# A change to a kernel

A Trainium2 kernel in raw Bass for eight cores. Each change is traced through the code before it is run; then its result is given, and at the end why.

## The inputs

From the reference program:

~~~python
D_MODEL = 2048
BATCH = 4
SEQ = 2048
DEPTH = 1
MEM_TOKENS = 256
ROPE_THETA = 10000.0
Q_BLOCK = 128
EPS = 1e-6
MLA_HEADS = 8
MLA_Q_RANK = 512
MLA_KV_RANK = 512
MLA_NOPE_DIM = 128
MLA_ROPE_DIM = 64
MLA_V_DIM = 128
DIFF_HEADS = 8
DIFF_HEAD_DIM = 64
DIFF_V_DIM = 2 * DIFF_HEAD_DIM
N_BRANCHES = 2
XATTN_HEADS = 4
XATTN_HEAD_DIM = 128
FFN_DIM = 5632
CONV_WIDTH = 3
IN_DIM = (MLA_Q_RANK + MLA_KV_RANK + MLA_ROPE_DIM + 2 * DIFF_HEADS * 2 * DIFF_HEAD_DIM
          + DIFF_HEADS * DIFF_V_DIM + N_BRANCHES * D_MODEL)
def setup_inputs(seed: int = 0) -> dict:
    key = jax.random.key(seed)
    ks = jax.random.split(key, 32)
    f32 = jnp.float32
    def dense(k, fan_in, fan_out):
        return jax.random.normal(k, (DEPTH, fan_in, fan_out), f32) * fan_in ** -0.5
    def gain(k, dim):
        return 1.0 + 0.02 * jax.random.normal(k, (DEPTH, dim), f32)
    x = jax.random.normal(ks[0], (BATCH, SEQ, D_MODEL), f32)
    mem = jax.random.normal(ks[1], (BATCH, MEM_TOKENS, D_MODEL), f32)
    positions = (jnp.arange(SEQ, dtype=jnp.int32)[None, :]
                 + jax.random.randint(ks[2], (BATCH, 1), 0, SEQ, dtype=jnp.int32))
    return {
        'x': x,
        'mem': mem,
        'positions': positions,
        'g_mix_norm': gain(ks[3], D_MODEL),
        'w_in': dense(ks[4], D_MODEL, IN_DIM),
        'g_q_norm': gain(ks[5], MLA_Q_RANK),
        'w_uq': dense(ks[6], MLA_Q_RANK, MLA_HEADS * (MLA_NOPE_DIM + MLA_ROPE_DIM)),
        'g_kv_norm': gain(ks[7], MLA_KV_RANK),
        'w_ukv': dense(ks[8], MLA_KV_RANK, MLA_HEADS * (MLA_NOPE_DIM + MLA_V_DIM)),
        'w_o_mla': dense(ks[9], MLA_HEADS * MLA_V_DIM, D_MODEL),
        'lambda_q1': 0.1 * jax.random.normal(ks[10], (DEPTH, DIFF_HEAD_DIM), f32),
        'lambda_k1': 0.1 * jax.random.normal(ks[11], (DEPTH, DIFF_HEAD_DIM), f32),
        'lambda_q2': 0.1 * jax.random.normal(ks[12], (DEPTH, DIFF_HEAD_DIM), f32),
        'lambda_k2': 0.1 * jax.random.normal(ks[13], (DEPTH, DIFF_HEAD_DIM), f32),
        'g_diff_sub': gain(ks[14], DIFF_V_DIM),
        'w_o_diff': dense(ks[15], DIFF_HEADS * DIFF_V_DIM, D_MODEL),
        'w_out': dense(ks[16], D_MODEL, D_MODEL),
        'g_cross_norm': gain(ks[17], D_MODEL),
        'g_mem_norm': gain(ks[18], D_MODEL),
        'w_cross_q': dense(ks[19], D_MODEL, XATTN_HEADS * XATTN_HEAD_DIM),
        'w_cross_kv': dense(ks[20], D_MODEL, 2 * XATTN_HEADS * XATTN_HEAD_DIM),
        'w_cross_o': dense(ks[21], XATTN_HEADS * XATTN_HEAD_DIM, D_MODEL),
        'g_ffn_norm': gain(ks[22], D_MODEL),
        'w_up': dense(ks[23], D_MODEL, 2 * FFN_DIM),
        'conv_w': jax.random.normal(ks[24], (DEPTH, CONV_WIDTH, 2 * FFN_DIM), f32) * CONV_WIDTH ** -0.5,
        'conv_b': 0.01 * jax.random.normal(ks[25], (DEPTH, 2 * FFN_DIM), f32),
        'w_down': dense(ks[26], FFN_DIM, D_MODEL),
        'g_final': 1.0 + 0.02 * jax.random.normal(ks[27], (D_MODEL,), f32),
    }
~~~

## The kernel

This version passes the check below. Parts that the changes do not touch are left out, as marked.

~~~python
import math
import numpy as np
import concourse.bass as bass
import concourse.mybir as mybir
from concourse.bass_utils import run_bass_kernel_spmd
F32 = mybir.dt.float32
BF16 = mybir.dt.bfloat16
I32 = mybir.dt.int32
AF = mybir.ActivationFunctionType
ALU = mybir.AluOpType
AX = mybir.AxisListType
D = 2048
KC = 16
T = 2048
Q = 1025
# ... lines 16 to 18 left out
UNITS = [u for h in range(8) for u in [("d", h, g, p) for g in range(3) for p in range(16)] +
# ... lines 20 to 35 left out
R_KPE, R_DK, R_DQ, R_QP = 0, 4, 36, 60
class Signal:
    def __init__(self, nc, name, known, step=1):
        self.sem, self.step, self.n = nc.alloc_semaphore(name), step, 0
        self.after, self.known = {}, known.get(name, {})
    def up(self, *event):
        self.n += self.step
        self.after[event] = self.n
        return self.step
    def at(self, *event):
        return self.known[event] if self.known else self.step
class Waits:
    def __init__(self, engine):
        self.engine, self.passed = engine, {}
    def wait_ge(self, sem, value):
        if self.passed.get(sem.name, 0) < value:
            self.engine.wait_ge(sem, value)
            self.passed[sem.name] = value
def down_calls(qd):
    if qd < 3:
        return [(j, g) for j in range(KC) for g in range(3)]
# ... lines 57 to 75 stand in the diff
def weight_blocks():
    blocks = [(("ckv", b), "w_in", 0, KC, C_CKV + b * 256, 256) for b in range(2)]
    blocks += [(("dva",), "w_in", 0, KC, C_DV, 512), (("dvb",), "w_in", 0, KC, C_DV + 512, 512)]
    blocks += [(("kpe",), "w_in", 0, KC, C_KPE, 64)]
    blocks += [(("dk", b), "w_in", 0, KC, C_DK + b * 256, 256) for b in range(4)]
    blocks += [(("dq", b), "w_in", 0, KC, C_DQ + b * 256, 256) for b in range(4)]
    blocks += [(("cq", b), "w_in", 0, KC, C_CQ + b * 256, 256) for b in range(2)]
# ... lines 83 to 86 left out
    for jb in range(8):
        for h in {3: (0, 1), 5: (2,), 6: (3,)}.get(jb, ()):
            blocks += [(("xkv", h), "w_cross_kv", 0, KC, h * 256, 256)]
        for br, (wo, c) in enumerate((("w_o_mla", C_GA), ("w_o_diff", C_GB))):
# ... lines 91 to 118 left out
def _program(known):
    nc = bass.Bass("TRN2", target_bir_lowering=False)
    def din(name, shape, dt=F32):
        return nc.dram_tensor(name, list(shape), dt, kind="ExternalInput").ap()
# ... lines 123 to 129 left out
    wflat = din("wflat", [sum(nk * n * 128 for _, _, _, nk, _, n in weight_blocks())])
    outT = nc.dram_tensor("outT", [D * Q], F32, kind="ExternalOutput").ap()
    signals = {}
    def signal(name, step=1):
        signals[name] = Signal(nc, name, known, step)
        return signals[name]
    MM = signal("psum_full")
    ACT = signal("act_written")
    DVE = signal("dve_written")
# ... lines 139 to 155 left out
    def at(offset, name, shape, dt):
        return nc.alloc_sbuf_tensor_at(name, list(shape), dt, offset=top + offset)
# ... lines 158 to 161 left out
    B = 2624
# ... lines 163 to 170 left out
    xst = [at(B + p, "xst%d" % i, [128, 4, 512], F32) for i, p in enumerate((86080, 94400, 102720, 111040, 195200))]
# ... lines 172 to 190 left out
    vxe = at(B + 203392, "vxe", [128, 512], F32)
    rstd_tok = at(B + 205440, "rstd_tok", [128, 16], F32)
    rstd_q = at(B + 206080, "rstd_q", [128, Q], F32)
    dqm = at(B + 32800, "dqm", [128, 8, 2, Q], BF16)
    ob, oa = dqm[:, :, 0, :], dqm[:, :, 1, :]
    n4_rstd = at(B + 136000, "n4_rstd", [128, 2, 384], F32)
    n4_sq = at(B + 139840, "n4_sq", [128, 2, 4, 384], BF16)
# ... lines 198 to 207 stand in the diff
    qp = at(B + 189152, "qp", [128, Q], BF16)
    wslm = at(B + 191232, "wslm", [128, 3, 1024], BF16)
    pT = at(B + 197376, "pT", [128, 4, 2, 384], BF16)
    dinv = at(B + 203520, "dinv", [128, 2, 3], F32)
    dss = at(B + 203584, "dss", [128, 3], F32)
    drs = at(B + 203648, "drs", [128, 3], F32)
    minv = at(B + 203712, "minv", [128, 3], F32)
# ... lines 215 to 254 left out
    ps = nc.alloc_psum_tensor("ps", [128, 8, 512], F32)
    def x_slot(blk, i):
        return ((0, 1, 2, 3), (4, 1, 2, 3), (4, 2, 3, 4), (3, 4, 3, 4))[blk][i]
    def xr(kc, c0=0, n=Q, k=1):
# ... lines 259 to 267 left out
    for name, _, _, nk, _, n in weight_blocks():
# ... lines 269 to 271 left out
        loads.append((name, place, nk, n, i[0] % slots, tile))
        i[0] += 1
        place += nk * n * 128
    def weights(name, nk, n):
        s, tile, _ = slot_of[name]
        return tile[:, s, 0:nk * n].rearrange("p (k n) -> p k n", k=nk)
    bank_of = {}
    with nc.Block() as block:
        @block.tensor
        def _(pe):
            pw = Waits(pe)
            emptied = {}
            turn = [0]
            def claim(bank):
                if bank in emptied:
                    by, event = emptied[bank]
                    pw.wait_ge(by.sem, by.at(*event))
                return bank
            def turn_of(banks):
                b = banks[turn[0] % len(banks)]
                turn[0] += 1
                return claim(b)
            def loaded(name):
                w = slot_of[name][2]
                pw.wait_ge(w.sem, w.at(*name))
            turns = []
            def rope_later(r, bank2, np_, n, t):
                while turns:
                    rope(*turns.pop(0))
                turns.append((r, bank2, np_, n, t))
            def rope_rest():
                while turns:
                    rope(*turns.pop(0))
            def rope(r, bank2, np_, n, t):
                claim(bank2)
                pw.wait_ge(ACT.sem, ACT.at("rope_in", r))
# ... lines 308 to 310 left out
                emptied[bank2] = (DVE, ("rope_sin", r))
            pw.wait_ge(DVE.sem, DVE.at("ones"))
            def h_at(kc, t0, n):
                return hA[:, kc, t0:t0 + n] if t0 < 1024 else hB[:, kc, t0 - 1024:t0 - 1024 + n]
            tiles = list(range(6))
            def ckv_tiles(blk, ccs, chunk_first=False):
                t0 = blk * 512
                for cc in ccs:
                    bank_of["ckv", blk, cc] = turn_of(tiles)
                    loaded(("ckv", cc // 2))
                order = [(kc, cc) for kc in range(KC) for cc in ccs] if chunk_first else [(kc, cc) for cc in ccs for kc in range(KC)]
                for kc, cc in order:
                    wv = weights(("ckv", cc // 2), KC, 256)
                    b = bank_of["ckv", blk, cc]
                    pw.wait_ge(DVE.sem, DVE.at("h", blk, kc))
                    m = pe.matmul(ps[:, b, 0:512], lhsT=wv[:, kc, cc % 2 * 128:cc % 2 * 128 + 128], rhs=h_at(kc, t0, 512),
                                  start=kc == 0, stop=kc == KC - 1)
                    if kc == KC - 1:
                        m.then_inc(MM.sem, MM.up("ckv", blk, cc))
                        emptied[b] = (DVE, ("ckvn", blk, cc))
            def x_sum(blk):
                claim(6)
                pw.wait_ge(DVE.sem, DVE.at("accb", blk))
                pe.matmul(ps[:, 6, 0:512], lhsT=ones[:, :], rhs=accb[:, blk % 2, :], start=True,
                          stop=True).then_inc(MM.sem, MM.up("x_sum", blk))
                emptied[6] = (DVE, ("vxe", blk))
            def ckv_sum(blk):
                claim(7)
                for cc in range(4):
                    pw.wait_ge(ACT.sem, ACT.at("ckv_sq", blk, cc))
                    m = pe.matmul(ps[:, 7, 0:512], lhsT=ones[:, :], rhs=ckv_sq[:, cc, :], start=cc == 0, stop=cc == 3)
                m.then_inc(MM.sem, MM.up("ckv_sum", blk))
                emptied[7] = (DVE, ("ckv_w", blk))
            def dv_tile(half, tc):
# ... lines 345 to 347 left out
                b = bank_of["dv", half, tc] = turn_of(tiles)
                for kc in range(KC):
                    pw.wait_ge(DVE.sem, DVE.at("h", tc // 4, kc))
# ... lines 351 to 353 left out
                emptied[b] = (ACT, ("dv", half, tc))
# ... lines 355 to 376 left out
            def roped(r, wname, w0, rows, c0, n, src):
                loaded(wname)
                wv = weights(wname, KC, 64 if rows == 64 else 256)
                b = bank_of["rope", r] = turn_of(tiles)
                for kc in range(KC):
                    m = pe.matmul(ps[0:rows, b, 0:n], lhsT=wv[:, kc, w0:w0 + rows], rhs=src(kc, c0, n), start=kc == 0,
                                  stop=kc == KC - 1)
                m.then_inc(MM.sem, MM.up("rope_full", r))
                emptied[b] = (DVE, ("rope_cos", r))
                rope_later(r, 6 + r % 2, rows, n, ropet)
            pw.wait_ge(CMAT.sem, CMAT.at("cmat"))
            for g, (c0, n) in enumerate(KG):
                roped(R_KPE + g, ("kpe",), 0, 64, c0, n, h_at)
            for h in range(8):
                for g, (c0, n) in enumerate(KG):
                    roped(R_DK + h * 4 + g, ("dk", h // 2), h % 2 * 128, 128, c0, n, h_at)
            pw.wait_ge(DVE.sem, DVE.at("h_halo"))
            for h in range(8):
                for g, (c0, n) in enumerate(QG):
# ... lines 396 to 398 left out
            for g, (c0, n) in enumerate(QA):
                for cc in range(4):
# ... lines 401 to 407 left out
                    emptied[b] = (DVE, ("cqn", g, cc))
                    if g and cc == 0 or g == 2 and cc == 3:
                        gi = g if cc else g - 1
                        ni = QA[gi][1]
                        b = bank_of["n4", gi] = turn_of(every)
                        for kc in range(4):
                            pw.wait_ge(ACT.sem, ACT.at("n4", "sq", gi, kc))
                            m = pe.matmul(ps[:, b, 0:ni], lhsT=ones[:, :], rhs=n4_sq[:, gi % 2, kc, 0:ni], start=kc == 0,
                                          stop=kc == 3)
                        m.then_inc(MM.sem, MM.up("n4", "sum", gi))
# ... lines 418 to 441 stand in the diff
                    r, n = R_QP + h * 3 + i, QA[i][1]
                    pw.wait_ge(ACT.sem, ACT.at("rope_in", r))
                    pe.matmul(ps[0:64, b, 0:n], lhsT=cmat[0:64, 0:64], rhs=qpa[0:64, 0:n], start=True,
                              stop=True).then_inc(MM.sem, MM.up("rope_turned", r))
                    emptied[b] = (DVE, ("rope_sin", r))
                elif what == "kn":
# ... lines 448 to 467 stand in the diff
                pw.wait_ge(DVE.sem, DVE.at("o", kind, h, g))
                at_col = 0
                for ci, (q0, qn_) in enumerate(chunks_of(g)):
                    skip = at_col - q0
                    m = pe.matmul(ps[:, b, at_col:q0 + qn_], lhsT=src[0:qn_, ci, :], rhs=cmat[0:qn_, 128 + skip:128 + qn_],
                                  start=True, stop=True)
                    at_col = q0 + qn_
                m.then_inc(MM.sem, MM.up("turned", kind, h, g))
                emptied[b] = (DVE, ("turned", kind, h, g))
            def s_unit(u):
                kind, h, g, p = UNITS[u]
                c0, n = QA[g]
                for a in range(2):
                    b = claim(u % 2 * 2 + a)
                    if kind == "d":
                        pw.wait_ge(POOL.sem, POOL.at("dqm_zero"))
                        pw.wait_ge(DVE.sem, DVE.at("rope", R_DQ + h * 3 + 2))
                        m = pe.matmul(ps[:, b, 0:n], lhsT=dk[:, h, p * 128:(p + 1) * 128], rhs=dqm[:, h, a, c0:c0 + n],
                                      start=True, stop=True)
# ... lines 487 to 493 stand in the diff
                                      start=False, stop=True)
                    emptied[b] = (ACT, ("exp", u))
                m.then_inc(MM.sem, MM.up("scores", u))
            def pv_unit(u):
                kind, h, g, p = UNITS[u]
                pw.wait_ge(ACT.sem, ACT.at("exp", u))
                for a in range(2):
                    if kind == "d":
# ... lines 502 to 515 stand in the diff
            s_unit(1)
            for u in range(len(UNITS)):
                if u + 2 < len(UNITS):
                    s_unit(u + 2)
                for step, *what in side[u]:
                    if step == "fill":
                        fill(*what)
                    elif step == "turned":
                        turned(*what)
                pv_unit(u)
            for step, *what in side[len(UNITS)]:
                turned(*what)
            def memory_kv(h):
# ... lines 529 to 531 left out
                for kc in range(KC):
                    pw.wait_ge(DVE.sem, DVE.at("memn", kc))
# ... lines 534 to 536 left out
                emptied[b] = (ACT, ("kx", h))
# ... lines 538 to 543 left out
                emptied[b] = (ACT, ("vx", h))
            for jb in range(8):
                if jb == 3:
                    b = bank_of["n6"] = turn_of(every)
                    pw.wait_ge(DVE.sem, DVE.at("macc"))
                    pe.matmul(ps[:, b, 0:256], lhsT=ones[:, :], rhs=maccb[:, :], start=True,
                              stop=True).then_inc(MM.sem, MM.up("n6", "sum"))
                    emptied[b] = (ACT, ("n6", "ln"))
                if jb > 3:
                    memory_kv(jb - 4)
                for br, src in enumerate((oa, ob)):
# ... lines 555 to 557 left out
                    for jl in range(2):
                        cs = slice(jl * 128, (jl + 1) * 128)
                        for g, (c0, n) in enumerate(QG):
# ... lines 561 to 565 left out
                            emptied[b] = (DVE, ("gate", jb, br, jl, g))
                            b = bank_of["y", jb, br, jl, g] = turn_of(every)
                            pw.wait_ge(DVE.sem, DVE.at("turned", "m", 7, g))
# ... lines 569 to 572 left out
                            emptied[b] = (DVE, ("y", jb, br, jl, g))
            for j in range(KC):
                loaded(("out", j // 2))
                wv = weights(("out", j // 2), KC, 256)
                for g, (c0, n) in enumerate(QG):
                    b = bank_of["out", j, g] = turn_of(every)
                    for kc in range(KC):
                        pw.wait_ge(DVE.sem, DVE.at("mt", kc // 2, kc % 2, g))
# ... lines 581 to 583 left out
                    emptied[b] = (DVE, ("out", j, g))
            def q_part(g, h, chunks):
# ... lines 586 to 589 left out
                for kc in chunks:
                    pw.wait_ge(ACT.sem, ACT.at("h2", kc))
                    m = pe.matmul(ps[:, b, 0:n], lhsT=wv[:, kc, h % 2 * 128:h % 2 * 128 + 128], rhs=h2[:, kc, c0:c0 + n],
                                  start=kc == 0, stop=kc == KC - 1)
                if chunks[-1] == KC - 1:
                    m.then_inc(MM.sem, MM.up("qx", g, h))
                    emptied[b] = (DVE, ("qx", g, h))
            for h in range(4):
                bank_of["qx", 0, h] = claim(4 + h)
                q_part(0, h, range(KC - 1))
            for g, (c0, n) in enumerate(QG):
                claim(g)
                pw.wait_ge(DVE.sem, DVE.at("acc5b"))
                pe.matmul(ps[:, g, 0:n], lhsT=ones[:, :], rhs=acc5b[:, c0:c0 + n], start=True,
                          stop=True).then_inc(MM.sem, MM.up("n5", "sum", g))
                emptied[g] = (ACT, ("n5", "ln", g))
# ... lines 606 to 608 left out
            def xo_pair(g, jp):
# ... lines 610 to 614 left out
                for a in range(2):
                    claim(b + a)
                    for kc in range(4):
                        pw.wait_ge(DVE.sem, DVE.at("oc", g, kc))
                        m = pe.matmul(ps[:, b + a, 0:n], lhsT=wv[:, kc, (2 * jp + a) * 128:(2 * jp + a + 1) * 128],
                                      rhs=oc[:, kc, c0:c0 + n], start=kc == 0, stop=kc == 3)
                    emptied[b + a] = (DVE, ("xo", g, jp))
                m.then_inc(MM.sem, MM.up("xo", g, jp))
            for g, (c0, n) in enumerate(QG):
                for h in range(4):
                    i = g * 4 + h
                    pw.wait_ge(ACT.sem, ACT.at("vx", 3))
                    for a in range(2):
                        claim(a)
                        pw.wait_ge(DVE.sem, DVE.at("qx", g, h))
# ... lines 630 to 641 left out
                    pw.wait_ge(ACT.sem, ACT.at("xexp", g, h))
# ... lines 643 to 652 left out
            def row_sums(nm, g, b, sq, n, squared):
                bank_of[nm, g] = b
                for kc in range(KC):
                    pw.wait_ge(ACT.sem, ACT.at(nm, "sq", g, squared(kc)))
# ... lines 657 to 659 left out
            for qd in range(NQ):
                for cl in range(CPQ):
                    jj = qd * CPQ + cl
                    for s in range(2):
                        loaded(("up", jj, s))
                        wv = weights(("up", jj, s), KC, 128)
                        for g, (c0, n) in enumerate(QG):
# ... lines 667 to 671 left out
                            for kc in range(KC):
                                by = DVE if kc % 4 == 3 else ACT
                                pw.wait_ge(by.sem, by.at("h3", g, kc))
                                m = pe.matmul(ps[:, b, 0:n], lhsT=wv[:, kc, :], rhs=h3[:, kc, c0:c0 + n],
                                              start=kc == 0, stop=kc == KC - 1)
                            m.then_inc(MM.sem, MM.up("up", jj, s, g))
                            emptied[b] = (DVE, ("up", jj, s, g))
                def down_part(j, g, chunks, qd=qd):
# ... lines 680 to 683 left out
                    for kc in chunks:
                        pw.wait_ge(DVE.sem, DVE.at("aT", qd * CPQ + kc))
# ... lines 686 to 703 left out
        def _(act):
# ... lines 705 to 793 left out
            for g, (c0, n) in enumerate(KG):
                rope_in(R_KPE + g, bank_of["rope", R_KPE + g], 64, n, ropet)
            for h in range(8):
                for g, (c0, n) in enumerate(KG):
                    rope_in(R_DK + h * 4 + g, bank_of["rope", R_DK + h * 4 + g], 128, n, ropet)
            for h in range(8):
                for g, (c0, n) in enumerate(QG):
                    rope_in(R_DQ + h * 3 + g, bank_of["rope", R_DQ + h * 3 + g], 128, n, ropet)
# ... lines 802 to 807 left out
            aw.wait_ge(DVE.sem, DVE.at("rope", R_DQ + 23))
            for g, (c0, n) in enumerate(QA):
# ... lines 810 to 823 left out
            def exp_unit(u):
                kind, h, g, p = UNITS[u]
                n = QA[g][1]
                aw.wait_ge(MM.sem, MM.at("scores", u))
                if u > 3:
                    aw.wait_ge(MM.sem, MM.at("pv", u - 4))
                act.activation(out=pT[:, u % 4, :, 0:n], in_=ps[:, u % 2 * 2:u % 2 * 2 + 2, 0:n], func=AF.Exp,
                               scale=float(64.0 ** -0.5 if kind == "d" else 192.0 ** -0.5)).then_inc(ACT.sem, ACT.up("exp", u))
            side = side_steps()
            exp_unit(0)
            for u in range(len(UNITS)):
# ... lines 835 to 842 stand in the diff
                            aw.wait_ge(MM.sem, MM.at("rope_turned", r - 1))
                        act.activation(out=qpa[0:64, 0:n], in_=ps[0:64, bank_of["qp", h, i], 0:n],
                                       func=AF.Copy).then_inc(ACT.sem, ACT.up("rope_in", r))
                    if step == "fin":
                        h, g = what
                        rows = chunks_of(g)[0][1]
                        aw.wait_ge(DVE.sem, DVE.at("d_sum", h, g))
                        act.activation(out=drs[0:rows, :], in_=dss[0:rows, :], func=AF.Ln, bias=cst[0:rows, CS_EPS2:CS_EPS2 + 1],
                                       scale=float(1.0 / (128.0 * (1.0 - LAM_INIT) ** 2))).then_inc(ACT.sem, ACT.up("d_ln", h, g))
                        aw.wait_ge(ACT.sem, ACT.at("d_ln", h, g))
                        act.activation(out=drs[0:rows, :], in_=drs[0:rows, :], func=AF.Exp,
                                       scale=-0.5).then_inc(ACT.sem, ACT.up("d_rstd", h, g))
            i = 0
            for jb in range(8):
# ... lines 857 to 875 left out
                for br in range(2):
                    for jl in range(2):
                        for g, (c0, n) in enumerate(QG):
# ... lines 879 to 889 left out
            for g, (c0, n) in enumerate(QG):
# ... lines 891 to 905 left out
            for g, (c0, n) in enumerate(QG):
# ... lines 907 to 939 left out
                aw.wait_ge(DVE.sem, DVE.at("up", jj, s, 2))
# ... lines 941 to 951 left out
            for g, (c0, n) in enumerate(QL):
# ... lines 953 to 964 left out
        def _(v):
            vw = Waits(v)
            def after(*event):
                vw.wait_ge(DVE.sem, DVE.at(*event))
            def tt(out, in0, in1, op, *event):
                v.tensor_tensor(out=out, in0=in0, in1=in1, op=op).then_inc(DVE.sem, DVE.up(*event))
            def tables(nm, pi_, r, m, i):
                vw.wait_ge(POS.sem, POS.at(nm))
                step = [0]
                def done(ins, *event):
                    step[0] += 1
                    ins.then_inc(DVE.sem, DVE.up(nm, *(event or (step[0],))))
# ... lines 977 to 993 left out
            def rope(r, b, b2, np_, n, cos_ap, sin_ap, t, out):
# ... lines 995 to 1035 left out
            def x_roots(blk):
# ... lines 1037 to 1039 left out
                v.tensor_scalar(out=vxe[:, :], in0=ps[:, 6, 0:512], scalar1=float(EPS / D), scalar2=float(EPS * EPS), op0=ALU.mult,
                                op1=ALU.add).then_inc(DVE.sem, DVE.up("vxe", blk))
# ... lines 1042 to 1045 left out
                for i in range(4):
                    tt(tokt[:, i, :], rstd_at(blk)[:, i * 128:(i + 1) * 128], cmat[:, 128:256], ALU.mult, "tokt", blk, i)
                after("tokt", blk, 3)
                v.reduce_sum(out=rstd_tok[:, blk * 4:blk * 4 + 4], in_=tokt[:, :, :],
                             axis=AX.X).then_inc(DVE.sem, DVE.up("rstd_tok", blk))
                if blk == 2:
                    v.tensor_copy(out=rstd_q[:, 1024:Q], in_=rstd_hi[:, 0:1]).then_inc(DVE.sem, DVE.up("rstd_halo"))
            def ckv_out(blk):
                vw.wait_ge(MM.sem, MM.at("ckv_sum", blk))
                after("vxe", blk)
                v.scalar_tensor_tensor(out=vxe[:, :], in0=ps[:, 7, 0:512], scalar=float(1.0 / 512), in1=vxe[:, :], op0=ALU.mult,
                                       op1=ALU.add).then_inc(DVE.sem, DVE.up("ckv_w", blk))
# ... lines 1058 to 1081 left out
            for i in range(2):
                tt(lamt[:, i * 64:(i + 1) * 64], lamv[:, i * 128:i * 128 + 64], lamv[:, i * 128 + 64:i * 128 + 128], ALU.mult,
                   "lam_mul", i)
            after("lam_mul", 1)
            v.reduce_sum(out=lamc[:, 2:3], in_=lamt[:, 0:64], axis=AX.X).then_inc(DVE.sem, DVE.up("lam_dot0"))
            v.reduce_sum(out=lamc[:, 3:4], in_=lamt[:, 64:128], axis=AX.X).then_inc(DVE.sem, DVE.up("lam_dots"))
            for i, (tab, rs, ready) in enumerate(((sin_lo, rstd_q, "sin"), (sin_hi, rstd_hi, "sin"), (cos_lo, rstd_q, "cos"),
                                                  (cos_hi, rstd_hi, "cos"))):
                vw.wait_ge(ACT.sem, ACT.at("rk", ready))
                tt(tab[:, :], tab[:, :], rs[:, :], ALU.mult, "fold", i)
            vw.wait_ge(ACT.sem, ACT.at("lam_exp"))
            tt(lamc[:, 0:1], lamc[:, 2:3], lamc[:, 3:4], ALU.subtract, "lam_diff")
            after("lam_diff")
            v.tensor_scalar(out=lamc[:, 0:1], in0=lamc[:, 0:1], scalar1=float(LAM_INIT), scalar2=None,
                            op0=ALU.add).then_inc(DVE.sem, DVE.up("lam"))
# ... lines 1097 to 1100 left out
            def key_tables(g, c0, n, rows):
                if g < 2:
                    return cos_lo[0:rows, c0:c0 + n], sin_lo[0:rows, c0:c0 + n]
                return cos_hi[0:rows, c0 - 1024:c0 - 1024 + n], sin_hi[0:rows, c0 - 1024:c0 - 1024 + n]
            for g, (c0, n) in enumerate(KG):
                rope(R_KPE + g, bank_of["rope", R_KPE + g], 6 + (R_KPE + g) % 2, 64, n, *key_tables(g, c0, n, 64), ropet,
                     kpe[0:64, c0:c0 + n])
            for h in range(8):
                for g, (c0, n) in enumerate(KG):
                    r = R_DK + h * 4 + g
                    rope(r, bank_of["rope", r], 6 + r % 2, 128, n, *key_tables(g, c0, n, 128), ropet, dk[:, h, c0:c0 + n])
            vw.wait_ge(MM.sem, MM.at("rope_full", R_DK + 31))
            for h in range(8):
                for g, (c0, n) in enumerate(QG):
                    r = R_DQ + h * 3 + g
                    rope(r, bank_of["rope", r], 6 + r % 2, 128, n, cos_lo[:, c0:c0 + n], sin_lo[:, c0:c0 + n], ropet,
                         (dqm[0:64, h, 0, c0:c0 + n], dqm[64:128, h, 1, c0:c0 + n]))
            for g, (c0, n) in enumerate(QA):
# ... lines 1119 to 1122 left out
                tt(w, ps[:, bank_of["n4", g], 0:n], rstd_q[:, c0:c0 + n], ALU.mult, "n4", "w", g)
                after("n4", "w", g)
                tt(w, w, rstd_q[:, c0:c0 + n], ALU.mult, "n4", "w2", g)
# ... lines 1126 to 1130 left out
            def fill(h, what, i):
                b = bank_of[what, h, i]
                if what == "qn":
                    c0, n = QA[i]
                    vw.wait_ge(MM.sem, MM.at("qn", h, i))
                    tt(qn[:, c0:c0 + n], ps[:, b, 0:n], rstd_q[:, c0:c0 + n], ALU.mult, "qn", h, i)
                elif what == "qp":
                    c0, n = QA[i]
                    r = R_QP + h * 3 + i
                    if r > R_QP:
                        after("rope", r - 1)
                    vw.wait_ge(ACT.sem, ACT.at("rope_in", r))
                    tt(qpt[0:64, 0, 0:n], ps[0:64, b, 0:n], cos_lo[0:64, c0:c0 + n], ALU.mult, "rope_cos", r)
                elif what == "turn":
                    c0, n = QA[i]
                    r = R_QP + h * 3 + i
                    vw.wait_ge(MM.sem, MM.at("rope_turned", r))
                    tt(qpt[0:64, 1, 0:n], ps[0:64, b, 0:n], sin_lo[0:64, c0:c0 + n], ALU.mult, "rope_sin", r)
                    after("rope_sin", r)
                    tt(qp[0:64, c0:c0 + n], qpt[0:64, 0, 0:n], qpt[0:64, 1, 0:n], ALU.add, "rope", r)
                elif what == "kn":
                    c0, n = KG[i]
                    vw.wait_ge(MM.sem, MM.at("kn", h, i))
                    v.tensor_copy(out=kn[:, c0:c0 + n], in_=ps[:, b, 0:n]).then_inc(DVE.sem, DVE.up("kn", h, i))
                else:
                    vw.wait_ge(MM.sem, MM.at("vm", h, i))
                    v.tensor_copy(out=vm[:, i * 4:(i + 1) * 4, 0:128],
                                  in_=ps[:, b, :].rearrange("p (a b) -> p a b", a=4)).then_inc(DVE.sem, DVE.up("vm", h, i))
# ... lines 1159 to 1184 stand in the diff
                if h + g:
# ... lines 1186 to 1192 stand in the diff
                i = h * 3 + g
                b = 4 + g % 2
                vw.wait_ge(MM.sem, MM.at("pv", u))
                v.reciprocal(out=minv[0:rows, :], in_=ps[0:rows, b, 128:389:130]).then_inc(DVE.sem, DVE.up("m_inv", h, g))
                after("m_inv", h, g)
                if i > 1:
                    vw.wait_ge(MM.sem, MM.at("turned", "m", (i - 2) // 3, (i - 2) % 3))
                for ci in range(3):
                    v.tensor_scalar(out=om[0:rows, i % 2, ci, :], in0=ps[0:rows, b, ci * 130:ci * 130 + 128],
                                    scalar1=minv[0:rows, ci:ci + 1], scalar2=None,
                                    op0=ALU.mult).then_inc(DVE.sem, DVE.up(*(("o_read", "m", h, g) if ci == 2 else
                                                                             ("om", h, g, ci))))
                DVE.after["o", "m", h, g] = DVE.n
            def turned(kind, h, g):
                c0, n = QA[g]
                b = bank_of["turned", kind, h, g]
                vw.wait_ge(MM.sem, MM.at("turned", kind, h, g))
                if kind == "d":
                    v.tensor_scalar(out=ob[:, h, c0:c0 + n], in0=ps[:, b, 0:n], scalar1=ccol(CS_GDIFF), scalar2=None,
                                    op0=ALU.mult).then_inc(DVE.sem, DVE.up("turned", kind, h, g))
                else:
                    v.tensor_copy(out=oa[:, h, c0:c0 + n], in_=ps[:, b, 0:n]).then_inc(DVE.sem, DVE.up("turned", kind, h, g))
            side = side_steps()
# ... lines 1216 to 1222 stand in the diff
                        turned(*what)
                if kind == "d" and p == 15:
                    o_diff(u, h, g)
                if kind == "m" and p == 7:
                    o_latent(u, h, g)
            for step, *what in side[len(UNITS)]:
                turned(*what)
            held = {}
            i = 0
            for jb in range(8):
                if jb == 2:
                    for a in range(2):
                        vw.wait_ge(ACT.sem, ACT.at("msq", a))
                        v.reduce_sum(out=(macc, macc2)[a][:, :], in_=msq[:, :, :].rearrange("p k t -> p t k"),
                                     axis=AX.X).then_inc(DVE.sem, DVE.up("msq_read", a))
                    after("msq_read", 1)
                    tt(maccb[:, :], macc[:, :], macc2[:, :], ALU.add, "macc")
# ... lines 1240 to 1244 left out
                for br in range(2):
                    for jl in range(2):
                        for g, (c0, n) in enumerate(QG):
# ... lines 1248 to 1251 left out
                            tt(sg[:, i % 2, 0:n], ps[:, bank_of["gate", jb, br, jl, g], 0:n], rstd_q[:, c0:c0 + n], ALU.mult,
# ... lines 1253 to 1265 left out
                            if br == 1:
                                after("y", jb, br, jl, g)
                                tt(mt[:, jb * 2 + jl, c0:c0 + n], mtmp[:, i % 2, 0:n], t1[:, jl, c0:c0 + n], ALU.add, "mt", jb,
# ... lines 1269 to 1271 left out
            def gather_squares(j):
# ... lines 1273 to 1277 left out
                elif j < KC - 1:
                    tt(acc5[:, :], acc5[:, :], sq5[:, j % 2, :], ALU.add, "acc5", j)
                else:
                    tt(acc5b[:, :], acc5[:, :], sq5[:, j % 2, :], ALU.add, "acc5b")
            for j in range(KC):
                vw.wait_ge(XRES[j // 4].sem, XRES[j // 4].at("xres"))
                for g, (c0, n) in enumerate(QG):
                    vw.wait_ge(MM.sem, MM.at("out", j, g))
                    tt(xr(j, c0, n), ps[:, bank_of["out", j, g], 0:n], xr(j, c0, n), ALU.add, "out", j, g)
# ... lines 1287 to 1290 left out
            def q_out(g, h):
# ... lines 1292 to 1294 left out
                tt(qx[:, h, c0:c0 + n], ps[:, bank_of["qx", g, h], 0:n], n5_rstd[:, c0:c0 + n], ALU.mult, "qx", g, h)
            def xo_add(g, jp):
# ... lines 1297 to 1299 left out
                tt(xr(2 * jp, c0, n, 2), ps[:, b:b + 2, 0:n], xr(2 * jp, c0, n, 2), ALU.add, "xo", g, jp)
# ... lines 1301 to 1307 left out
            for g, (c0, n) in enumerate(QG):
                for h in range(4):
# ... lines 1310 to 1316 left out
                    tt(oc[:, h, c0:c0 + n], ps[:, 2, 0:n], xinv[:, (g * 4 + h) % 2, 0:n], ALU.mult, "oc", g, h)
# ... lines 1318 to 1329 left out
            for qd in range(NQ):
                for cl in range(CPQ):
                    jj = qd * CPQ + cl
                    pb = jj % 2
                    for s in range(2):
# ... lines 1335 to 1339 left out
                        for g, (c0, n) in enumerate(QG):
                            if jj == 0:
                                vw.wait_ge(ACT.sem, ACT.at("n7", "rstd", g))
                            vw.wait_ge(MM.sem, MM.at("up", jj, s, g))
                            tt(ubuf[:, pb, s, 1 + c0:1 + c0 + n], ps[:, bank_of["up", jj, s, g], 0:n], n7_rstd[:, c0:c0 + n],
                               ALU.mult, "up", jj, s, g)
                        vw.wait_ge(ACT.sem, ACT.at("tap1", jj, s))
                        v.scalar_tensor_tensor(out=c, in0=ubuf[:, pb, s, 0:Q], scalar=ccol(CS_CW + col), in1=c, op0=ALU.mult,
                                               op1=ALU.add).then_inc(DVE.sem, DVE.up("tap0", jj, s))
                        after("tap0", jj, s)
                        v.scalar_tensor_tensor(out=c, in0=ubuf[:, pb, s, 2:Q + 2], scalar=ccol(CS_CW + 176 + col), in1=c,
                                               op0=ALU.mult, op1=ALU.add).then_inc(DVE.sem, DVE.up("tap2", jj, s))
# ... lines 1352 to 1355 left out
                    tt(aT[:, cl, :], cbuf[:, pb, 0, :], cbuf[:, pb, 1, :], ALU.mult, "aT", jj)
                for j, g in down_calls(qd):
                    c0, n = (QG if qd < 3 else QL)[g]
                    vw.wait_ge(MM.sem, MM.at("down", qd, j, g))
                    tt(xr(j, c0, n), ps[:, bank_of["down", qd, j, g], 0:n], xr(j, c0, n), ALU.add, "down", qd, j, g)
# ... lines 1361 to 1365 left out
        def _(pool):
            ow = Waits(pool)
# ... lines 1368 to 1374 left out
            for h in range(8):
                last_use["uq", h] = ("qn", h, 2)
                last_use["ukv", h] = ("vm", h, 3)
# ... lines 1378 to 1391 left out
            for name, place, nk, n, s, tile in loads:
                if (tile.name, s) in held:
                    ow.wait_ge(MM.sem, MM.at(*last_use[held[tile.name, s]]))
                if name == ("kpe",):
                    ow.wait_ge(DVE.sem, DVE.at("acc", 3, 7))
                    pool.memset(dv[:, :, :, 128:129], 1.0).then_inc(POOL.sem, POOL.up("dv_ones"))
                if name == ("dk", 0):
                    ow.wait_ge(MM.sem, MM.at("dv", 1, 15))
                if name == ("cq", 0):
                    ow.wait_ge(MM.sem, MM.at("rope_full", R_DK + 31))
                    ow.wait_ge(POOL.sem, POOL.at("dv_ones"))
                    pool.memset(dqm[64:128, :, 0, :], 0.0).then_inc(POOL.sem, POOL.up("dqm_zero0"))
                    ow.wait_ge(POOL.sem, POOL.at("dqm_zero0"))
                    pool.memset(dqm[0:64, :, 1, :], 0.0).then_inc(POOL.sem, POOL.up("dqm_zero"))
                if name == ("uq", 0):
                    ow.wait_ge(MM.sem, MM.at("cq", 2, 3))
                    ow.wait_ge(POOL.sem, POOL.at("dqm_zero"))
                    pool.memset(vm[:, :, 128:129], 1.0).then_inc(POOL.sem, POOL.up("vm_ones"))
                    ow.wait_ge(POOL.sem, POOL.at("vm_ones"))
                    pool.memset(qp[64:128, :], 0.0).then_inc(POOL.sem, POOL.up("qp_zero"))
# ... lines 1412 to 1418 stand in the diff
                    ow.wait_ge(DVE.sem, DVE.at("turned", "m", 7, 2))
                if name == ("xq", 0):
                    ow.wait_ge(MM.sem, MM.at("vx", 3))
                if name == ("xo",):
                    ow.wait_ge(MM.sem, MM.at("out", 15, 2))
                if name == ("down", 3, 0):
                    ow.wait_ge(MM.sem, MM.at("n7", "sum", 2))
                if name == ("down", 3, 6):
                    ow.wait_ge(MM.sem, MM.at("up", 43, 1, 2))
# ... lines 1428 to 1431 left out
            for g, (c0, n) in enumerate(QL):
                ow.wait_ge(ACT.sem, ACT.at("n8", "rstd", g))
# ... lines 1434 to 1437 left out
        def _(sp):
# ... lines 1439 to 1454 left out
            sw.wait_ge(DVE.sem, DVE.at("turned", "m", 7, 2))
# ... lines 1456 to 1468 left out
            for g, (c0, n) in enumerate(QL):
# ... lines 1470 to 1479 left out
def _host_inputs(inp):
# ... lines 1481 to 1510 left out
    shared = {
        "cst": cst, "lamv": np.ascontiguousarray(lamv), "cmat": cmat,
        "wflat": np.concatenate([np.asarray(inp[w][0], np.float32)[r0:r0 + nk * 128, c0:c0 + n].reshape(nk, 128, n)
                                 .transpose(1, 0, 2).reshape(-1) for _, w, r0, nk, c0, n in weight_blocks()]),
# ... lines 1515 to 1517 left out
    for c in range(8):
        b, half = divmod(c, 2)
# ... lines 1520 to 1527 left out
        in_maps.append(m)
# ... lines 1529 to 1544 left out
~~~

## The check

Each version is built for the chip and then run in the instruction-level simulator with its race detector on. The run must end, and the outputs must be finite and agree with the reference within bounds. A version can fail by a data race, a semaphore race, a deadlock, NaN or inf, wrong values, a read of memory that it has not written, or a refusal by the build. The simulator fills memory that was never written with NaN and refuses most reads of bytes that still belong to an earlier tile.

## Change 1, to the kernel above

~~~diff
--- before.py
+++ after.py
@@ -57,19 +57,22 @@
     return [(j, g) for g in range(3) for j in range(KC)]
 def chunks_of(g):
     return [(0, 128), (128, 128), (256, 128)] if g < 2 else [(0, 86), (86, 86), (171, 86)]
+PLACES = [("qp", 0, (0, 0)), ("qn", 0, (1, 2)), ("turn", 0, (4,)), ("kn", 0, (5, 6, 7, 8)), ("kn", 1, (9, 10, 11, 12)),
+          ("kn", 2, (13, 14, 15, 15)), ("qp", 1, (16, 16)), ("qn", 1, (17, 18)), ("turn", 1, (19,)), ("kn", 3, (20, 21, 22, 23)),
+          ("vm", 0, (25, 26, 27, 28)), ("vm", 1, (29, 30, 31, 32)), ("qp", 2, (32, 32)), ("qn", 2, (33, 34)), ("turn", 2, (35,)),
+          ("vm", 2, (36, 37, 38, 39)), ("vm", 3, (42, 44, 48, 48))]
 def side_steps():
-    tiles = [(w, g) for g in range(3) for w in ("qp", "qn", "turn")] + [("kn", i) for i in range(4)] + [("vm", i) for i in range(4)]
-    places = [0, 0, 3, 6, 9, 12, 16, 16, 19, 22, 25, 28, 32, 32, 35, 38, 41]
     side = [[] for _ in range(len(UNITS) + 1)]
     for u, (kind, h, g, p) in enumerate(UNITS):
         if kind == "d" and g + p == 0:
-            for (w, i), k in zip(tiles, places):
-                side[u + k].append(("fill", h, w, i))
+            for w, i, places in PLACES:
+                for part, k in enumerate(places):
+                    side[u + k].append(("fill", h, w, i, part, len(places)))
         if kind == "d" and p == 15:
             side[u + 5].append(("fin", h, g))
-            side[u + 8].append(("turned", "d", h, g))
+            side[u + 9].append(("turned", "d", h, g))
         if kind == "m" and p == 7:
-            side[min(u + 5, len(UNITS))].append(("turned", "m", h, g))
+            side[min(u + 4, len(UNITS))].append(("turned", "m", h, g))
     return side
 def gate_calls():
     return [(jb, br, jl, g) for jb in range(8) for br in range(2) for jl in range(2) for g in range(3)]
@@ -198,10 +201,9 @@
     cqn = at(B + 127744, "cqn", [128, 4, Q], BF16)
     qpt = at(B + 136000, "qpt", [128, 2, 384], F32)
     qpa = at(B + 139072, "qpa", [128, 384], BF16)
-    dt1 = at(B + 139840, "dt1", [128, 3, 128], F32)
-    dd = at(B + 141376, "dd", [128, 3, 128], F32)
-    od = at(B + 142912, "od", [128, 3, 128], BF16)
-    om = at(B + 143680, "om", [128, 2, 3, 128], BF16)
+    do = at(B + 139840, "do", [128, 2, 3, 130], F32)
+    od = at(B + 142976, "od", [128, 3, 128], BF16)
+    om = at(B + 143744, "om", [128, 2, 3, 128], BF16)
     kn = at(B + 178816, "kn", [128, T], BF16)
     vm = at(B + 182912, "vm", [128, 16, 130], BF16)
     qn = at(B + 187072, "qn", [128, Q], BF16)
@@ -418,24 +420,33 @@
                         emptied[b] = (DVE, ("n4", "w", gi))
             fill_turn = [0]
             def fill_bank():
-                b = 6 + fill_turn[0] % 2
                 fill_turn[0] += 1
-                return claim(b)
-            def fill(h, what, i):
-                b = bank_of[what, h, i] = fill_bank()
+                if 6 + fill_turn[0] % 2 in unfinished:
+                    fill_turn[0] += 1
+                return claim(6 + fill_turn[0] % 2)
+            unfinished = []
+            def fill(h, what, i, part, parts):
+                last = part == parts - 1
+                if part == 0:
+                    bank_of[what, h, i] = fill_bank()
+                    unfinished.append(bank_of[what, h, i])
+                b = bank_of[what, h, i]
+                if last:
+                    unfinished.remove(b)
+                mine = range(part * 4 // parts, (part + 1) * 4 // parts)
                 if what in ("qn", "qp"):
                     loaded(("uq", h))
                     wv = weights(("uq", h), 4, 192)
                     c0, n = QA[i]
                     rows, cs = (128, slice(0, 128)) if what == "qn" else (64, slice(128, 192))
-                    for kc in range(4):
+                    for kc in mine:
                         pw.wait_ge(DVE.sem, DVE.at("cqn", i, kc))
                         m = pe.matmul(ps[0:rows, b, 0:n], lhsT=wv[:, kc, cs], rhs=cqn[:, kc, c0:c0 + n], start=kc == 0,
                                       stop=kc == 3)
-                    if what == "qn":
+                    if last and what == "qn":
                         m.then_inc(MM.sem, MM.up("qn", h, i))
                         emptied[b] = (DVE, ("qn", h, i))
-                    else:
+                    elif last:
                         m.then_inc(MM.sem, MM.up("rope_full", R_QP + h * 3 + i))
                         emptied[b] = (DVE, ("rope_cos", R_QP + h * 3 + i))
                 elif what == "turn":
@@ -448,20 +459,22 @@
                     loaded(("ukv", h))
                     wv = weights(("ukv", h), 4, 256)
                     c0, n = KG[i]
-                    for kc in range(4):
+                    for kc in mine:
                         m = pe.matmul(ps[:, b, 0:n], lhsT=wv[:, kc, 0:128], rhs=ckvn[:, kc, c0:c0 + n], start=kc == 0,
                                       stop=kc == 3)
-                    m.then_inc(MM.sem, MM.up("kn", h, i))
-                    emptied[b] = (DVE, ("kn", h, i))
+                    if last:
+                        m.then_inc(MM.sem, MM.up("kn", h, i))
+                        emptied[b] = (DVE, ("kn", h, i))
                 else:
                     wv = weights(("ukv", h), 4, 256)
-                    for sub in range(4):
+                    for sub in mine:
                         tc = i * 4 + sub
                         for kc in range(4):
                             m = pe.matmul(ps[:, b, sub * 128:(sub + 1) * 128], lhsT=ckvn[:, kc, tc * 128:(tc + 1) * 128],
                                           rhs=wv[:, kc, 128:256], start=kc == 0, stop=kc == 3)
-                    m.then_inc(MM.sem, MM.up("vm", h, i))
-                    emptied[b] = (DVE, ("vm", h, i))
+                    if last:
+                        m.then_inc(MM.sem, MM.up("vm", h, i))
+                        emptied[b] = (DVE, ("vm", h, i))
             def turned(kind, h, g):
                 b = bank_of["turned", kind, h, g] = fill_bank()
                 src = od if kind == "d" else om[:, (h * 3 + g) % 2]
@@ -487,7 +500,9 @@
                     else:
                         kc = 2 * p + a
                         pw.wait_ge(POOL.sem, POOL.at("qp_zero"))
-                        pw.wait_ge(DVE.sem, DVE.at("kn", h, 3))
+                        pw.wait_ge(DVE.sem, DVE.at("kn", h, kc // 4))
+                        pw.wait_ge(DVE.sem, DVE.at("qn", h, g))
+                        pw.wait_ge(DVE.sem, DVE.at("rope", R_QP + h * 3 + g))
                         pe.matmul(ps[:, b, 0:n], lhsT=kn[:, kc * 128:(kc + 1) * 128], rhs=qn[:, c0:c0 + n], start=True,
                                   stop=False)
                         m = pe.matmul(ps[:, b, 0:n], lhsT=kpe[:, kc * 128:(kc + 1) * 128], rhs=qp[:, c0:c0 + n],
@@ -502,14 +517,14 @@
                         kc, b, value = p, 4 + a, dv[:, p, h, 0:129]
                     else:
                         kc, b, value = 2 * p + a, 4 + g % 2, vm[:, 2 * p + a, 0:129]
-                        pw.wait_ge(DVE.sem, DVE.at("vm", h, 3))
+                        pw.wait_ge(DVE.sem, DVE.at("vm", h, kc // 4))
                     if kc == 0:
                         claim(b)
                     for ci, (q0, qn_) in enumerate(chunks_of(g)):
                         m = pe.matmul(ps[0:qn_, b, ci * 130:ci * 130 + 129], lhsT=pT[:, u % 4, a, q0:q0 + qn_], rhs=value,
                                       start=kc == 0 and ci == 0, stop=kc == 15, skip_group_check=True)
                     if kc == 15:
-                        emptied[b] = (DVE, ("o_read", kind, h, g))
+                        emptied[b] = (DVE, ("o_read", kind, h, g, a) if kind == "d" else ("o_read", kind, h, g))
                 m.then_inc(MM.sem, MM.up("pv", u))
             side = side_steps()
             s_unit(0)
@@ -835,8 +850,8 @@
                 if u + 1 < len(UNITS):
                     exp_unit(u + 1)
                 for step, *what in side[u]:
-                    if step == "fill" and what[1] == "qp":
-                        h, _, i = what
+                    if step == "fill" and what[1] == "qp" and what[3] == what[4] - 1:
+                        h, _, i, _, _ = what
                         r, n = R_QP + h * 3 + i, QA[i][1]
                         aw.wait_ge(MM.sem, MM.at("rope_full", r))
                         if r > R_QP:
@@ -1159,26 +1174,30 @@
             def o_diff(u, h, g):
                 rows = chunks_of(g)[0][1]
                 vw.wait_ge(MM.sem, MM.at("pv", u))
-                v.reciprocal(out=dinv[0:rows, 0, :], in_=ps[0:rows, 4, 128:389:130]).then_inc(DVE.sem, DVE.up("d_inv", h, g, 0))
-                v.reciprocal(out=dinv[0:rows, 1, :], in_=ps[0:rows, 5, 128:389:130]).then_inc(DVE.sem, DVE.up("d_inv", h, g, 1))
-                after("d_inv", h, g, 1)
+                if h + g:
+                    after("o", "d", *divmod(h * 3 + g - 1, 3))
+                for a in range(2):
+                    v.tensor_copy(out=do[0:rows, a].rearrange("p c n -> p (c n)"),
+                                  in_=ps[0:rows, 4 + a, 0:390]).then_inc(DVE.sem, DVE.up("o_read", "d", h, g, a))
+                after("o_read", "d", h, g, 1)
+                v.reciprocal(out=dinv[0:rows, :, :], in_=do[0:rows, :, :, 128]).then_inc(DVE.sem, DVE.up("d_inv", h, g))
+                after("d_inv", h, g)
                 v.tensor_scalar(out=dinv[0:rows, 1, :], in0=dinv[0:rows, 1, :], scalar1=lamc[0:rows, 1:2], scalar2=None,
                                 op0=ALU.mult).then_inc(DVE.sem, DVE.up("d_lam", h, g))
                 after("d_lam", h, g)
                 for ci in range(3):
-                    v.tensor_scalar(out=dt1[0:rows, ci, :], in0=ps[0:rows, 5, ci * 130:ci * 130 + 128],
+                    v.tensor_scalar(out=do[0:rows, 1, ci, 0:128], in0=do[0:rows, 1, ci, 0:128],
                                     scalar1=dinv[0:rows, 1, ci:ci + 1], scalar2=None,
                                     op0=ALU.mult).then_inc(DVE.sem, DVE.up("d_part", h, g, ci))
                 after("d_part", h, g, 2)
                 for ci in range(3):
-                    v.scalar_tensor_tensor(out=dd[0:rows, ci, :], in0=ps[0:rows, 4, ci * 130:ci * 130 + 128],
-                                           scalar=dinv[0:rows, 0, ci:ci + 1], in1=dt1[0:rows, ci, :], op0=ALU.mult,
-                                           op1=ALU.add).then_inc(DVE.sem, DVE.up(*(("o_read", "d", h, g) if ci == 2 else
-                                                                                ("d_diff", h, g, ci))))
-                after("o_read", "d", h, g)
-                tt(dt1[0:rows], dd[0:rows], dd[0:rows], ALU.mult, "d_sq", h, g)
+                    v.scalar_tensor_tensor(out=do[0:rows, 0, ci, 0:128], in0=do[0:rows, 0, ci, 0:128],
+                                           scalar=dinv[0:rows, 0, ci:ci + 1], in1=do[0:rows, 1, ci, 0:128], op0=ALU.mult,
+                                           op1=ALU.add).then_inc(DVE.sem, DVE.up("d_diff", h, g, ci))
+                after("d_diff", h, g, 2)
+                tt(do[0:rows, 1, :, 0:128], do[0:rows, 0, :, 0:128], do[0:rows, 0, :, 0:128], ALU.mult, "d_sq", h, g)
                 after("d_sq", h, g)
-                v.reduce_sum(out=dss[0:rows, :], in_=dt1[0:rows], axis=AX.X).then_inc(DVE.sem, DVE.up("d_sum", h, g))
+                v.reduce_sum(out=dss[0:rows, :], in_=do[0:rows, 1, :, 0:128], axis=AX.X).then_inc(DVE.sem, DVE.up("d_sum", h, g))
             def fin(h, g):
                 rows = chunks_of(g)[0][1]
                 vw.wait_ge(ACT.sem, ACT.at("d_rstd", h, g))
@@ -1186,7 +1205,7 @@
                     i = h * 3 + g - 1
                     vw.wait_ge(MM.sem, MM.at("turned", "d", i // 3, i % 3))
                 for ci in range(3):
-                    v.tensor_scalar(out=od[0:rows, ci, :], in0=dd[0:rows, ci, :], scalar1=drs[0:rows, ci:ci + 1], scalar2=None,
+                    v.tensor_scalar(out=od[0:rows, ci, :], in0=do[0:rows, 0, ci, 0:128], scalar1=drs[0:rows, ci:ci + 1], scalar2=None,
                                     op0=ALU.mult).then_inc(DVE.sem, DVE.up(*(("o", "d", h, g) if ci == 2 else ("od", h, g, ci))))
             def o_latent(u, h, g):
                 rows = chunks_of(g)[0][1]
@@ -1216,7 +1235,8 @@
             for u, (kind, h, g, p) in enumerate(UNITS):
                 for step, *what in side[u]:
                     if step == "fill":
-                        fill(*what)
+                        if what[3] == what[4] - 1:
+                            fill(*what[0:3])
                     elif step == "fin":
                         fin(*what)
                     else:
@@ -1412,7 +1432,7 @@
                 if name == ("wo", 0, 0):
                     ow.wait_ge(MM.sem, MM.at("scores", UNITS.index(("d", 3, 2, 15))))
                 if name == ("wo", 0, 1):
-                    ow.wait_ge(MM.sem, MM.at("pv", UNITS.index(("d", 7, 2, 15))))
+                    ow.wait_ge(MM.sem, MM.at("vm", 7, 3))
                 if name == ("wo", 1, 0):
                     ow.wait_ge(MM.sem, MM.at("pv", len(UNITS) - 1))
                 if name == ("xkv", 0):
~~~

### Trace

1. The diff in its order.
- `PLACES`/`side_steps`: fills get split into parts at offsets 0 to 48 of a head; turned "d" moves from u+8 to u+9, turned "m" from u+5 to u+4.
- SBUF: `dt1`, `dd` go; `do` [128,2,3,130] F32 appears at B+139840; `od` and `om` shift by 64 bytes.
- PE: `fill_bank` skips unfinished banks (6, 7); `fill` works a slice `mine`; increments only at the last part.
- `s_unit`: the wait on `kn` h,3 becomes `kn` h,kc//4 plus `qn` and `rope`. `pv_unit`: the wait on `vm` h,3 becomes `vm` h,kc//4; `emptied` for "d" gains an index a.
- ACT: qp only at its last part.
- DVE: `o_diff` copies banks 4 and 5 out to `do` first, then computes in SBUF; `fin` reads `do`; fills only at the last part.
- Pool: ("wo",0,1) waits on `vm` 7,3.

2. Bytes. `do` takes 2·3·130·4 = 3120, so 139840 to 142960; `od` 142976 to 143744; `om` 1536 more, to 145280. Before, `om` ended at 145216. `n4_sq` covers 139840 to 145984, so the extra 64 bytes fall inside a range this printed tensor already owns. Is `n4_sq` dead by then? PE reads it for ("n4","sum",gi) before any unit; the first `do` write waits for `pv` of unit 15, later on the same `MM` count. Ordered. Other tensors' declarations are left out.

3. Part slicing. parts=4 gives kc 0, 1, 2, 3; parts=2 gives (0,1), (2,3); "turn" has one part and ignores `mine`. No slice is empty, so `m` always exists. For kn 0, kc=0 with start at place 5, kc=3 with stop and `MM.up` at place 8. For kn 2 places (13,14,15,15), both last parts run in order in loop 15. vm: each part is a whole sub of 128 columns; a later sub's start clears bits of finished subs only, not data, so they stand.

4. Can a foreign matmul enter an unfinished bank? A head has 48 "d" and, by `p == 7` and three g, 24 "m" units. Turned "d" falls at offsets 24, 40, 56; turned "m" at 59, 67 and 75, which is offset 3 of the next head. Fills in progress cover 1–2, 5–8, 9–12, 13–15, 17–18, 20–23, 25–28, 29–32, 33–34, 36–39, 42–48. None contains 24, 40, 56, 59, 67 or 3. At 32, vm 1's last part precedes qp 2 in list order, so it is already removed. The skip would also have covered an overlap. `claim` at part 0 waits for the bank's last DVE reader, set at that user's last part. Banks stay disjoint.

5. Scores and their inputs. Unit u0+48 is issued by PE in loop u0+46. It needs `kn` 0 (offset 8), `qn` h,0 (2) and rope (4). Unit u0+64 needs `qn` h,2 (34) and rope (35). kc=2p+a ranges 0 to 15 and `kn` piece kc//4 covers 512 tokens, 4 chunks of 128: the index matches. The old wait on kn 3 implied qn and rope through DVE order; these now have their own waits. `qp_zero` still waited, so the upper half of `qp` is filled.

6. vm at 42, 44, 48, 48: `pv_unit`(48) needs vm 0; vm 3 serves kc 12–15, p=6, unit 54. DVE runs the vm 3 copy at side[48], after `o_diff`(47), which needs only pv 47 and earlier sums. Nothing there depends on pv 48. No cycle.

7. Overwriting the previous head's data: `kn`, `vm`, `qn`, `qp` are rewritten by DVE after waits on `MM` events of the new head, which PE issues after all the last head's scores and pv (its last pv is in loop u0−1; the first rewrite, of `qn`, is at offset 2). The Trainium skill (TensorE) states that matmuls complete in program order, so these events cover the reads.

8. qp chain: both qp parts at one offset, ACT copies to `qpa` after `rope_full`, DVE reads the bank after `rope_in`, so ACT and DVE do not meet there. "turn" at 4 claims its bank after `rope_cos` or `qn`, issued at earlier offsets. `qpa` is rewritten after `rope_turned` r−1. The unpack `h, _, i, _, _` fits (h, what, i, part, parts). Closed by the tuple itself.

9. `o_diff`. `after("o","d",prev)` names the last `fin`, which ran 11 or more units earlier on DVE; it implies ACT finished `dss` and `drs` of the previous pair and `do` was read. Copies go with `o_read` a=0 and a=1; reciprocal of `do[...,128]` gives [rows,2,3], equal to `dinv`. Then d_lam, d_part in place on half 1, d_diff in half 0, d_sq back into half 1 after ("d_diff",2), d_sum: each dependent step waits on its predecessor. Values: O0/s0 − λ·O1/s1, as before. Every operand starts at partition 0, so no two SBUF inputs differ in quadrant, and only one input at a time is from PSUM.

10. The copy reads columns 0:390, but pv writes `ci * 130` to +129, so columns 129, 259 and 389 are not written by it. Were they ever? `ckv_tiles` goes round banks 0–5 with `ps[:, b, 0:512]`, 128 rows, 16 tiles: banks 4 and 5 are filled with finite numbers. The Trainium skill (PSUM) says a first matmul clears bits, not data, and that the unwritten bytes stay readable. Stale finite values land in `do[...,129]`, which nothing reads: all later slices are 0:128 or 128. How the simulator treats a read of a cleared element is not shown beyond following the bits; a residual risk.

11. Bank release. Unit (d,h,g+1,0) claims bank 4 on o_read a=0, bank 5 on a=1. "m" g=0 claims 4 from d 2,0; g=1 claims 5 from d 2,1; the next head's d claims 4 and 5 from m g=2 and g=1. No other printed line names the old four-part ("o_read","d",h,g) event.

12. Deadlock over turned. Turned "d" at u+9 waits on `fin` at DVE side[u+5], which waits on ACT `d_rstd`, behind exp u+6, whose scores PE issued in loop u+4. `fin`'s wait on the previous turned "d" is for an earlier loop. Turned "m" at u+4 waits on `o_latent`(u), needing pv u. At the end, min(u+4, len) is 576, handled after the loop on PE and DVE.

13. Pool: the old wait guarded `dv` until pv of (d,7,2,15), unit offset 47. `vm` 7,3 increments in loop 48, after pv 47 on PE, and also after the last `ckvn` read. So it is stronger than before, needed because vm 3 now ends later than pv 47. Last uses ("qn",h,2) and ("vm",h,3) remain the final reads of `uq` (qp 2 at 32, qn 2 at 34) and `ukv`.

14. Weighing: no race, cycle or wrong operand was found. The riskiest new access is the 390-column copy over gap columns; it closes through the earlier 512-column `ckv_tiles` writes and the 0:128 slices. The forecast is a pass, with doubt left for the unseen layout lines and the gap columns.

Verdict before the run: it passes the check (chance of passing: 85 in 100).

### Result

The version passed the check.

## Why change 1 passed

A near version failed with a data race:

~~~text
RaceCondition: Single-core race (core 0)
WRITE(wslg_101) without proper synchronization with prior op READ(ckvn_49) which is PE instruction #7757, but this WRITE is only synchronized with PE instructions through #7752. The current op is SDMA packets on SWDGE queue 0 (qPoolDynamic) engines 0,1,2,3,4,5,6,7,8,9,10,11,12,13,14,15 (#34 on engine 0).
Prior Instruction I-8972 :  PE Matmult out=[dt.float32@ps_set+3328:[[4096, 128], [1, 128]]] in=[dt.bfloat16@wslm_94_set+128:[[3072, 128], [1, 128]], dt.bfloat16@ckvn_49_set+1792:[[8192, 128], [1, 128]]] start_tensor_calc=True stop_tensor_calc=False tile_size=(128, 128) tile_position=(0, 0) 
[cut]
~~~

From that version to this one:

~~~diff
--- before.py
+++ after.py
@@ -1433,5 +1433,5 @@
                     ow.wait_ge(MM.sem, MM.at("scores", UNITS.index(("d", 3, 2, 15))))
                 if name == ("wo", 0, 1):
-                    ow.wait_ge(MM.sem, MM.at("pv", UNITS.index(("d", 7, 2, 15))))
+                    ow.wait_ge(MM.sem, MM.at("vm", 7, 3))
                 if name == ("wo", 1, 0):
                     ow.wait_ge(MM.sem, MM.at("pv", len(UNITS) - 1))
~~~

The most fragile place is the Pool load of ("wo", 0, 1). The message shows that its `wslg` destination shares bytes with `ckvn`.

Before the change, `vm` 3 sat whole at place 41, ahead of `pv` of ("d", 7, 2, 15) at offset 47, so waiting on that `pv` covered the last `ckvn` read. `PLACES` now gives `("vm", 3, (42, 44, 48, 48))`: subs 2 and 3 are issued in loop 48, after that `pv`.

The near version kept the old wait. Its message fits exactly. `ps_set+3328` is bank 6, column 256, so sub 2; `ckvn_49_set+1792` is kc 0, tc 14, so `vm` i = 3. The head is not printed; 7 is likely. The load was ordered only through PE #7752. After it, `s_unit` of offset 50 has four matmuls, which makes sub 2's first matmul #7757, if the count is of matmuls.

`MM.at("vm", 7, 3)` comes with the last matmul of sub 3. The Trainium skill's TensorE page says matmuls complete in program order, so this event covers every `ckvn` read and the old `pv` too. The deciding rule, that a load into reused bytes must be ordered after every compute instruction that reads them, comes from the message. A simulator pass settles nothing about the chip.

The trace in hindsight. The forecast was right. Step 13 decided it: the new wait is "needed because vm 3 now ends later than pv 47", and it comes "after the last `ckvn` read"; the near run confirms the first, and the pass bears out the second. 

Step 13's "The old wait guarded `dv`" rests on left-out layout; the message names `ckvn` and says nothing of `dv`. Step 2 likewise could not see the other declarations.

The pass settles, for the simulator, step 10's doubt about the 390-column copy reading gap columns 129, 259 and 389, and step 2's unseen layout. Step 14 ranked that copy as riskiest, above the Pool wait that the near version shows failing.

To carry over. When fills are split or moved later, find each load into reused memory whose wait names a milestone the last read used to precede, and check that the wait still names an event at or after that read.
